# A change to a kernel

A Trainium2 kernel in raw Bass. Each change is traced through the code before it is run; then its result is given, and at the end why.

## The inputs

From the reference program:

~~~python
D_MODEL = 1024
BATCH = 1
SEQ = 256
DEPTH = 2
MEM_LEN = 256
EPS = 1e-6
D_FF = 2816
CONV_WIDTH = 3
CONV_CH = D_MODEL // 2
SWA_HEADS = 8
SWA_KV_HEADS = 2
SWA_HEAD_DIM = 64
WINDOW = 128
MOBA_HEADS = 8
MOBA_KV_HEADS = 4
MOBA_HEAD_DIM = D_MODEL // MOBA_HEADS
MOBA_BLOCK = 256
MOBA_TOPK = 3
MOBA_Q_CHUNK = 16
REL_BUCKETS = 32
REL_MAX_DIST = 128
REL_HEADS = SWA_HEADS
XA_HEADS = 4
XA_HEAD_DIM = 128
XA_W = XA_HEADS * XA_HEAD_DIM
N_EVEN = (DEPTH + 1) // 2
N_ODD = DEPTH // 2
SWA_Q_W = SWA_HEADS * SWA_HEAD_DIM
SWA_KV_W = SWA_KV_HEADS * SWA_HEAD_DIM
EVEN_IN = 3 * CONV_CH + SWA_Q_W + 2 * SWA_KV_W
EVEN_MIX = CONV_CH + SWA_Q_W
MOBA_Q_W = MOBA_HEADS * MOBA_HEAD_DIM
MOBA_KV_W = MOBA_KV_HEADS * MOBA_HEAD_DIM
ODD_IN = MOBA_Q_W + 2 * MOBA_KV_W
DEPTH_2 = 1
CHUNK = 64
D_PLE = 256
D_CONV = 512
CONV_WIDTH_2 = 31
N_HEADS_GLA = 4
D_GLA_K = 256
D_GLA_V = 512
HEAD_K = D_GLA_K // N_HEADS_GLA
HEAD_V = D_GLA_V // N_HEADS_GLA
GATE_RANK = 16
GATE_TAU = 16.0
def setup_inputs(seed=0):
    out = dict(first_inputs(seed))
    for name, value in second_inputs(seed + 1).items():
        if name != "x":
            out[name + "_2"] = value
    return out
def setup_inputs(seed=0):
    import zlib
    import numpy as np
    out = dict(_drawn_inputs(seed))
    spreads = {}
    factors = {'ffn1_norm': 3.516,
     'ev_sinks': 4.247,
     'xa_norm': 8.0,
     'mem_norm': 8.0,
     'ffn2_norm': 5.214,
     'conv_b_2': 3.878,
     'conv_ln_g_2': 3.096,
     'conv_ln_b_2': 8.0,
     'gate_b_2': 3.905,
     'gla_norm_2': 3.432,
     'ffn2_norm_2': 3.567,
     'ple_norm_2': 7.155}
    for name, (base, spread) in spreads.items():
        noise = np.random.default_rng([zlib.crc32(name.encode()), seed]).standard_normal(out[name].shape)
        drawn = base * np.exp(spread * noise) if base else spread * noise
        out[name] = __import__('jax').numpy.asarray(drawn.astype(out[name].dtype))
    for name, factor in factors.items():
        out[name] = (out[name] * factor).astype(out[name].dtype)
    return out
~~~

## The kernel

This version passes the check below. Parts that the changes do not touch are left out, as marked.

~~~python
from contextlib import ExitStack
import numpy as np
import concourse.bass as bass
from concourse import mybir
P = 128
T = 256
NT = T // P
D = 1024
KD = D // P
FF = 2816
UC = 256
BLOCK = 512
NB = 6
LAST_FF = 5 * BLOCK
HALF = 1024
# ... lines 16 to 27 left out
RAW = 3
SPL = 6
# ... lines 30 to 36 left out
CONV_STRIPS = P // CONV_GROUP
# ... lines 38 to 49 left out
VECTORS, COL_OF, _at = [], {}, 0
# ... lines 51 to 57 left out
    COL_OF[_name] = _at
# ... lines 59 to 81 left out
def build(nc, a, out):
    units = []
# ... lines 84 to 107 left out
    def ffn(gate, up, down):
        ffns.append((len(units), gate, up, down))
        ffn_units(gate, up, down)
# ... lines 111 to 160 left out
    n_half = 2 * len(units)
    landed, in_slot = [], [0] * RAW
    for u, (kind, _) in enumerate(units):
        in_slot[u % RAW] += 32 if kind in (PAIRED, BOTH) else 16
        landed.append(in_slot[u % RAW])
    with ExitStack() as ctx:
        def sb(name, shape, dt=F32):
            return ctx.enter_context(nc.sbuf_tensor(name, shape, dt))
        raw = sb("raw", [P, RAW, 2 * HALF])
        w_hi = sb("w_hi", [P, SPL, HALF], F32R)
        w_lo = sb("w_lo", [P, SPL, HALF], F32R)
        x = sb("x", [P, NT, D])
        xT = sb("xT", [P, KD, 2, T], F32R)
        xT_hi, xT_lo = xT[:, :, 0, :], xT[:, :, 1, :]
# ... lines 175 to 193 left out
        table = sb("table", [8, 32])
        bank = ctx.enter_context(nc.psum_tensor("bank", [P, 8, 512], F32))
# ... lines 196 to 210 left out
        mem_in = arena[:, 8192:10240].rearrange("p (t d) -> p t d", t=NT)
# ... lines 212 to 256 left out
        groups_of_pair = 2 * CONV_STRIPS
        strips = [arena[:, at:at + groups_of_pair * STRIP].rearrange("p (g c) -> p g c", c=STRIP) for at in (7268, 2120)]
        def tap_weights(tile):
            m = (memT_lo if tile >= 2 else memT_hi)[:, :, :].rearrange("p k t -> p (k t)").bitcast(F32)
            return m[:, (tile % 2) * HALF:(tile % 2 + 1) * HALF].rearrange("p (j c) -> p j c", c=CONV_GROUP)
# ... lines 262 to 274 stand in the diff
            k_nat_psum k_nat_ready glu_ready glu_stored first_strips_loaded second_strips_loaded conv_psum conv_evac o_square gated pair_summed mean_psum var_in var_psum gate_ready gate_added with_gain last_d first_guess pool_root ple_rstd_ready final_sq_ready final_rstd_ready act_result dve_result""".split()
        sem = {n: ctx.enter_context(nc.semaphore(n)) for n in names}
        raw_ready = [ctx.enter_context(nc.semaphore(f"raw_ready{i}")) for i in range(RAW)]
        block = ctx.enter_context(nc.Block())
        def d_bank(t, n):
# ... lines 280 to 286 left out
        def raw_half(v):
            kind = units[v // 2][0]
            slot = raw[:, (v // 2) % RAW, :]
            hi, lo = w_hi[:, v % SPL, :], w_lo[:, v % SPL, :]
            if kind in (ROWS, WIDE, BOTH):
                return slot[:, (v % 2) * HALF:(v % 2 + 1) * HALF], hi, lo
            if kind == COLS:
                src = slot.rearrange("p (k f) -> p k f", k=KD)[:, :, (v % 2) * P:(v % 2 + 1) * P]
                return src, *(m.rearrange("p (k f) -> p k f", k=KD) for m in (hi, lo))
            if kind == PAIRED:
                src = slot.rearrange("p (h k i d) -> p i k h d", k=KD, h=2, i=2)[:, v % 2]
# ... lines 298 to 305 stand in the diff
            return 8 + 12 * (b - 1) if b else 0
        out_rows = out[0].rearrange("(t p) d -> p t d", p=P)
        @block.sync
        def _(sp):
            def load_x(n):
                part = slice(n * UC, (n + 1) * UC)
                sp.dma_start(x[:, :, part], a["x"][0].rearrange("(t p) d -> p t d", p=P)[:, :, part])\
                    .then_inc(sem[f"x{n}_loaded"], 16)
            def load(u, src, i=None):
                slot = u % RAW
                if u >= RAW:
                    ready = 2 * (u - RAW) + 2
                    sp.wait_ge(sem["lo_ready"], ready if i is None else ready + LOOP_HALVES * i)
                kind = units[u][0]
                if kind == RANK:
                    dst = raw[:, slot, 0:HALF].rearrange("p (k f) -> p k f", k=KD)
                elif kind == PAIRED:
                    for h in range(2):
                        dst = raw[:, slot, h * HALF:(h + 1) * HALF].rearrange("p (k c) -> p k c", k=KD)
                        sp.dma_start(dst, src[:, :, h, :]).then_inc(raw_ready[slot], 16)
                    return
                elif kind == BOTH:
                    dst = raw[:, slot, :].rearrange("p (k w f) -> p w k f", k=4, w=2)
                    for n in range(2):
                        sp.dma_start(dst[:, n], src[n]).then_inc(raw_ready[slot], 16)
                    return
                elif kind == ROWS:
                    dst = raw[:, slot, :].rearrange("p (s n) -> p s n", s=2)
                elif kind == WIDE:
                    dst = raw[:, slot, :].rearrange("p (k f) -> p k f", k=4)
                else:
                    dst = raw[:, slot, :].rearrange("p (k f) -> p k f", k=KD)
                if u == 0:
                    sp.dma_start(col_rows[0:FIRST_ROWS, 0, :], rows_of_vector(a["ffn1_norm"]))\
# ... lines 340 to 350 stand in the diff
                    sp.dma_start(dst[:, 2:4, :], src[:, 2:4, :]).then_inc(raw_ready[slot], 16)
                    for n in range(2, 4):
                        load_x(n)
                    return
                sp.dma_start(dst, src).then_inc(raw_ready[slot], 16)
            u = 0
            done = 0
            while u < len(units):
                if done < len(ffns) and u == ffns[done][0]:
# ... lines 360 to 384 stand in the diff
                    load(u, units[u][1])
                    u += 1
            for n in range(2):
                sp.wait_ge(sem["act_result"], n + 1)
                part = slice(n * 512, (n + 1) * 512)
                sp.dma_start(out_rows[:, 0, part], result[:, 0, part]).then_inc(sem["out_stored"], 16)
            for n, part in enumerate((slice(512, 768), slice(768, D))):
                sp.wait_ge(sem["dve_result"], n + 1)
                sp.dma_start(out_rows[:, 1, part], result[:, 1, part]).then_inc(sem["out_stored"], 16)
            sp.wait_ge(sem["out_stored"], 16 * 6)
        @block.gpsimd
        def _(pool):
# ... lines 397 to 404 left out
            with nc.allow_non_contiguous_dma(reason="1024 values by channel"):
                pool.dma_start(cols[:, FIRST_ROWS:FIRST_COLS], a["mem_norm"].rearrange("(k p) -> p k", p=P))\
                    .then_inc(sem["mem_gain_loaded"], 16)
            pool.wait_ge(sem["table_loaded"], 16)
            starts = bucket_starts()
            for b in range(32):
                lo, hi = 256 - starts[b + 1], 256 - starts[b]
# ... lines 412 to 416 left out
            for name, n, at in VECTORS[2:]:
                if name != "conv_w_2":
                    pool.dma_start(col_rows[at % P:at % P + n, at // P, :], rows_of_vector(a[name]))\
                        .then_inc(sem["vectors_loaded"], 16)
            first_taps = COL_OF["first_taps"] - 2 * P
            pool.dma_start(col_rows[first_taps:first_taps + CONV_TAPS, 2, :], a["conv_w_2"][0, :, 0:P])\
                .then_inc(sem["vectors_loaded"], 16)
            pool.wait_ge(sem["rows_zero"], 1)
            for r in range(CONV_STRIPS):
                taps = a["conv_w_2"][0, r * CONV_STEPS:min((r + 1) * CONV_STEPS, CONV_TAPS), :]
                n = taps.shape[0] * (4 * P // CONV_GROUP)
                pool.dma_start(col_rows[0:n, 1, r * CONV_GROUP:(r + 1) * CONV_GROUP],
                               taps.rearrange("j (s c) -> (j s) c", c=CONV_GROUP)).then_inc(sem["vectors_loaded"], 16)
# ... lines 430 to 504 left out
        def _(act):
            c = Counter(act, sem)
            v_next = [0]
            def split(i=None, v=None):
                v = v_next[0] if v is None else v
                if v >= n_half:
                    return
                slot = (v // 2) % RAW
                if v % 2 == 0 or v == 1:
                    need = landed[v // 2]
                    act.wait_ge(raw_ready[slot], need if i is None else need + 16 * LOOP_HALVES // 2 // RAW * i)
                if v >= SPL:
                    need = v - SPL + 1
                    act.wait_ge(sem["half_done"], need if i is None else need + LOOP_HALVES * i)
                src, hi, _ = raw_half(v)
                act.activation(hi, src, ACT.Copy).then_inc(sem["hi_ready"], 1)
                if i is None:
                    v_next[0] += 1
# ... lines 523 to 533 left out
            def xT_his(gain, hi, by_bank=False, ks=range(KD)):
                for k in ks:
                    if by_bank:
                        if k % 2 == 0:
                            c.next("xT_psum")
                        src = bank[:, 2 + k % 4 // 2, (k % 2) * T:(k % 2 + 1) * T]
                    else:
                        c.next("xT_psum")
                        src = bank[:, k, 0:T]
                    last = act.activation(hi[:, k, :], src, ACT.Copy, scale=gain_of(gain, k))
                    if not by_bank or k % 2:
                        last.then_inc(sem["xT_hi_ready"], 1)
            def norm(gain):
                xT_his(gain, xT_hi, ks=range(4))
                c.next("residual", 3)
                mean_square(0)
                c.next("residual")
# ... lines 551 to 557 stand in the diff
                gate_at = 4 if b else 6
                def silu():
# ... lines 560 to 565 stand in the diff
                    for t in range(NT):
                        act.activation(act_gate[:, t, 0:n], bank[:, t, 0:n], ACT.Silu, scale=rstd[:, t:t + 1])\
                            .then_inc(sem["gate_done"], 1)
                def hidden_high(tiles, src_tiles):
                    act.wait_ge(sem["hid_T_ready"], plus(f.b0 + b + (1 if b == NB - 1 and tiles.start else 0), 1))
                    act.activation(hid_hi[:, tiles, :], hid_T[:, src_tiles, :], ACT.Copy).then_inc(sem["hidden_hi_ready"], 1)
                if first is not None:
                    first()
                for n in range(n_splits):
# ... lines 575 to 580 stand in the diff
                        hidden_high(slice(4, 6), slice(0, 2))
                if after is not None:
                    after()
                if i is None:
                    v_next[0] = base + n_splits
            def memory_squares():
                act.wait_ge(sem["mem_loaded"], 16)
                for t in range(NT):
                    mean_square(t, mem_in, mem_sq)
            def memory_scale():
                c.next("mem_rstd_ready")
                for t in range(NT):
                    act.activation(mem_in[:, t, :], mem_in[:, t, :], ACT.Copy, scale=mem_rstd[:, t:t + 1])\
                        .then_inc(sem["mem_normed"], 1)
# ... lines 595 to 606 stand in the diff
                    ffn_block(f, 1, first=memory_squares)
                    def memory_part(part):
                        act.wait_ge(sem["mem_gain_loaded"], 16)
                        xT_his(COL_OF["mem"], memT_hi, by_bank=True, ks=range(4 * part, 4 * part + 4))
                    ffn_block(f, 2, first=memory_scale, after=lambda: memory_part(0))
                    ffn_block(f, 3, after=lambda: memory_part(1))
                    ffn_block(f, 4)
                else:
                    with act.Fori(0, NB - 3) as i:
                        ffn_block(f, 1, i)
                    ffn_block(f, NB - 2)
                ffn_block(f, NB - 1)
                assert v_next[0] == f.v0 + FFN_HALVES + LEAD - 1
            def evac(n, dst, b, func=ACT.Copy, src=None):
                act.wait_ge(sem["half_done"], n)
                src = bank[:, b, :] if src is None else src
                act.activation(dst, src, func).then_inc(sem["nat_sb"], 1)
            def evac_nat(n, dst, b, func=ACT.Copy):
# ... lines 625 to 638 left out
            def evac_q(n, b):
                act.wait_ge(sem["half_done"], n)
                act.activation(q_sb[:, 2 * b:2 * b + 2, :], halves(bank[:, b, :]), ACT.Copy).then_inc(sem["q_ready"], 1)
# ... lines 642 to 656 left out
            def probT_copies(groups, which):
                for g in range(len(groups)):
                    c.next("probT_psum")
                    if g % 2 == which:
                        act.activation(probT[:, g, :], bank[:, PROBT_BANK[g], :], ACT.Copy)\
                            .then_inc(sem["probT_even"], 1)
            def y_hi(n_banks, dst):
                for n in range(n_banks):
# ... lines 665 to 696 stand in the diff
            evac_q(v + 2, 0)
            splits(2)
            evac_q(v + 4, 1)
            splits(2)
            evac(v + 6, conv_c[:, 0, :], 6)
# ... lines 702 to 705 left out
            act.activation(swa_vT, bank[:, 5, 0:T], ACT.Copy).then_inc(sem["vT_ready"], 1)
            splits(1)
            c.next("v_psum")
            for t in range(NT):
                last = act.activation(swa_v[:, t, :], bank[:, 7, t * P:(t + 1) * P], ACT.Copy,
# ... lines 711 to 713 left out
            for _ in range(4):
# ... lines 715 to 729 left out
            for n in range(2):
                act.wait_ge(sem["conv_ready"], n + 1)
                act.activation(yT_hi[:, 2 * n:2 * n + 2, :], halves(conv_y[:, n, :]), ACT.Copy).then_inc(sem["y_hi_ready"], 1)
# ... lines 733 to 782 left out
            def second_squares():
# ... lines 784 to 786 left out
                act.dma_start(gain_row[:, :], a["final_norm_2"].rearrange("(a n) -> a n", a=1).to_broadcast([P, D]))\
                    .then_inc(sem["gain_loaded"], 16)
# ... lines 789 to 813 left out
            def strip_loads(pair, name):
                act.wait_ge(sem["glu_stored"], 16 * (pair + 1))
                first = 0 if pair else CONV_STRIPS
# ... lines 817 to 840 left out
            act.activation(k_nat, bank[:, 4, :], ACT.Copy).then_inc(sem["k_nat_ready"], 1)
# ... lines 842 to 865 left out
            for n in range(4):
# ... lines 867 to 872 left out
                act.activation(yT_hi[:, n, :], conv_acc[:, n, :], ACT.Copy).then_inc(sem["y_hi_ready"], 1)
# ... lines 874 to 882 left out
            def square(t, c0, c1, part):
                act.wait_ge(sem["gate_added"], part + 1)
                act.activation(squares[:, t, c0:c1], x[:, t, c0:c1], ACT.Square, scale=1.0 / 32,
                               accum_out=final_sq[:, part:part + 1]).then_inc(sem["final_sq_ready"], 1)
# ... lines 887 to 894 left out
            act.wait_ge(sem["half_done"], n_half)
# ... lines 896 to 910 left out
            for n, part in enumerate(parts):
                act.wait_ge(sem["act_result"], 3 + n)
                act.dma_start(out_rows[:, 1, part], result[:, 1, part]).then_inc(sem["out_stored"], 16)
        @block.vector
        def _(dve):
            c = Counter(dve, sem)
            v_next = [0]
# ... lines 918 to 920 left out
            def split(i=None, v=None):
                v = v_next[0] if v is None else v
                if v >= n_half:
                    return
                dve.wait_ge(sem["hi_ready"], v + 1 if i is None else v + 1 + LOOP_HALVES * i)
                src, hi, lo = raw_half(v)
                dve.tensor_tensor(lo, src, hi.bitcast(F32), ALU.subtract).then_inc(sem["lo_ready"], 1)
                if i is None:
                    v_next[0] += 1
# ... lines 930 to 944 left out
            def rstd_of_both(done="dve_step"):
                c.next("mean_sq", 2)
                rsqrt(rstd, mean_sq, small[:, 4:6], small[:, 6:8], done)
# ... lines 948 to 977 left out
            def first_norm():
                dve.wait_ge(sem["gain_loaded"], 16)
                for t in range(NT):
                    for n in range(2):
                        part = slice(n * 512, (n + 1) * 512)
# ... lines 983 to 987 left out
                link(dve.tensor_tensor(rstd, rstd, first_rstd, ALU.mult), "late_rstd_ready")
# ... lines 989 to 995 left out
            def residual_part(t, n, scale):
                part = x[:, t, n * 512:(n + 1) * 512]
# ... lines 998 to 1005 left out
            def hidden_product(f, b, i):
                n = UC if b == NB - 1 else BLOCK
                done = 8 if b and b < NB - 1 else (4 if b else 8)
                dve.wait_ge(sem["half_done"], f.v0 + first_half(b) + done if i is None
                            else f.v0 + first_half(b) + done + LOOP_HALVES * i)
                for t in range(NT):
                    ready = 2 * (f.b0 + b) + t + 1
                    dve.wait_ge(sem["gate_done"], ready if i is None else ready + 2 * i)
                    up = bank[:, t, UC:2 * UC] if b == NB - 1 else bank[:, 2 + t, :]
                    dve.scalar_tensor_tensor(hidden[:, t, 0:n], up, rstd[:, t:t + 1], act_gate[:, t, 0:n],
                                             ALU.mult, ALU.mult).then_inc(sem["hidden_ready"], 1)
                ready = 2 * (f.b0 + b) + 2
                dve.wait_ge(sem["hidden_ready"], ready if i is None else ready + 2 * i)
            def hidden_transposes(b, rows):
                g = 32
                n_tiles = 2 if b == NB - 1 else 4
# ... lines 1022 to 1026 left out
                                             by_block[q * g:(q + 1) * g, c_, :, 0:n_tiles, :])
                if rows[-1] == 3:
                    last.then_inc(sem["hid_T_ready"], 1)
            def hidden_low(f, b, i):
                ready = f.b0 + b + 1
                dve.wait_ge(sem["hidden_hi_ready"], ready if i is None else ready + i)
# ... lines 1033 to 1043 stand in the diff
                if late:
                    second_norm()
                if b:
                    hidden_low(f, b - 1, i)
                n = 1
                if b == NB - 1:
                    for n in range(1, 4):
                        split(i, base + n)
                    hidden_product(f, b, i)
                    hidden_transposes(b, (0, 1, 2, 3))
                    split(i, base + 4)
                    hidden_low(f, b, i)
                    for n in range(5, 8):
                        split(i, base + n)
                    if before_residual is not None:
                        before_residual()
                    add_residual(0.5, between=lambda: split(i, base + 8))
# ... lines 1061 to 1066 stand in the diff
                    hidden_transposes(b, (0, 1))
                    if b:
                        split(i, base + 9)
                    hidden_transposes(b, (2, 3))
                    for n in range(10, n_splits):
                        split(i, base + n)
                if after is not None:
                    after()
                if i is None:
                    v_next[0] = base + n_splits
# ... lines 1077 to 1087 stand in the diff
                    ffn_block(f, 1, after=memory_rstd)
                    def memory_part(part):
                        dve.wait_ge(sem["mem_gain_loaded"], 16)
                        xT_los(COL_OF["mem"], memT_hi, memT_lo, by_bank=True, ks=range(4 * part, 4 * part + 4))
                    ffn_block(f, 2, after=lambda: memory_part(0))
                    ffn_block(f, 3, after=lambda: memory_part(1))
                    ffn_block(f, 4)
                else:
                    with dve.Fori(0, NB - 2) as i:
                        ffn_block(f, 1, i)
                ffn_block(f, NB - 1, before_residual=vector_columns if n_ffn[0] == 1 else None)
                return f.v0 + FFN_HALVES
            def halves(m):
                return m.rearrange("p (s t) -> p s t", s=2)
            def logits(groups, sinks, biased):
                for g, (t, heads, nk) in enumerate(groups):
                    c.next("scores")
                    nh = len(heads)
                    m = slice(4 * g, 4 * g + nh)
# ... lines 1107 to 1144 left out
            def y_lo(n_banks, dst):
                for n in range(n_banks):
                    c.next("y_hi_ready")
                    lo, src, hi = dst(n)
                    dve.tensor_tensor(lo, src, hi.bitcast(F32), ALU.subtract).then_inc(sem["y_lo_ready"], 1)
            def memory_rstd():
                c.next("mean_sq", 2)
                rsqrt(mem_rstd, mem_sq, small[:, 4:6], small[:, 6:8], done="mem_rstd_ready")
            def vector_columns():
                c.next("vectors_psum")
                link(dve.tensor_copy(cols[:, FIRST_COLS:N_COLS], bank[:, 2, FIRST_COLS:N_COLS]))
                g, final = COL_OF["ffn1_2"], COL_OF["final"]
# ... lines 1157 to 1173 stand in the diff
            for n in range(2):
                link(dve.memset(conv_v[:, n, 0:2], 0.0))
            dve.wait_ge(sem["sinks_loaded"], 16)
            link(dve.tensor_scalar(neg_sink, sink, -1.0, None, ALU.mult))
            split()
# ... lines 1179 to 1184 left out
            def conv_taps(n):
                y = halves(conv_y[:, n, :])
                w = COL_OF["conv_w"]
# ... lines 1188 to 1231 left out
            end = v + 8
# ... lines 1233 to 1248 left out
            end = cross(0, end)
            norm(COL_OF["ffn2"], scale=1.0, n_done=end)
            end = ffn()
            norm(COL_OF["ffn1"] + KD, scale=0.5, n_done=end)
            end = ffn()
# ... lines 1254 to 1284 left out
            end = cross(1, v + 9)
            norm(COL_OF["ffn2"] + KD, scale=1.0, n_done=end)
            end = ffn()
            norm("both", scale=0.5, n_done=end)
            end = ffn(late=True)
# ... lines 1290 to 1386 left out
            for n in range(2):
                dve.wait_ge(sem["nat_sb"], NAT_BEFORE_2 + 7 + n)
                part = o_nat[:, :, n * T:(n + 1) * T]
                dve.tensor_tensor(part, part, g_r[:, :, n * T:(n + 1) * T], ALU.mult).then_inc(sem["gated"], 1)
# ... lines 1391 to 1399 left out
            dve.tensor_tensor(centred[:, :, :], conv_acc[:, :, :], bank[:, 1, None, 0:T].to_broadcast([P, 4, T]),
                              ALU.subtract).then_inc(sem["var_in"], 1)
# ... lines 1402 to 1430 left out
            end = ffn()
# ... lines 1432 to 1434 left out
            dve.wait_ge(sem["gain_loaded"], 32)
            link(dve.tensor_scalar(gain_row[:, :], gain_row[:, :], -ROOT_SCALE, None, ALU.mult))
            dve.wait_ge(sem["half_done"], n_half - 4)
            def gated(t, c0, c1, d):
                gate = ple_gate[:, t, c0:c1]
                dve.wait_ge(sem["gate_ready"], 2 * t + c0 // 512 + 1)
                link(dve.tensor_tensor(gate, gate, d, ALU.mult))
                dve.tensor_tensor(x[:, t, c0:c1], x[:, t, c0:c1], gate, ALU.add).then_inc(sem["gate_added"], 1)
            def with_gain(t, c0, c1, part):
                dve.wait_ge(sem["gate_added"], part + 1)
# ... lines 1445 to 1482 left out
        def _(pe):
            c = Counter(pe, sem)
            v_next = [0]
            def split_ready(v, i):
                pe.wait_ge(sem["lo_ready"], v + 1 if i is None else v + 1 + LOOP_HALVES * i)
# ... lines 1488 to 1529 left out
            def nat_unit(b, xs):
                v = take()
                split_ready(take(), None)
                slot = v % SPL
# ... lines 1534 to 1564 left out
                        last.then_inc(sem["xT_psum"], 1)
            def rest_of_x():
                c.next("residual", 2)
                for t in range(NT):
                    x_transposes(t, range(4, KD))
# ... lines 1570 to 1597 left out
            def ffn(late=False, first_up=None, first_transposes=None):
                v0, b0 = 2 * ffns[n_ffn[0]][0], NB * n_ffn[0]
# ... lines 1600 to 1610 left out
                def gate_up(b, i=None, before_up=None):
                    v = v0 + first_half(b)
                    ready = 2 * (b0 + b)
                    pe.wait_ge(sem["gate_done"], ready if i is None else ready + 2 * i)
                    if b == NB - 1:
                        pe.wait_ge(sem["hidden_ready"], ready)
                    for n in range(4):
                        block_half(v + n, 0, n, i)
                    if b == NB - 1:
                        return
                    pe.wait_ge(sem["hidden_ready"], ready if i is None else ready + 2 * i)
                    if before_up is not None:
# ... lines 1623 to 1625 left out
                def down(b, i=None, v=None, between=None):
                    ready = b0 + b + 1
                    pe.wait_ge(sem["hidden_lo_ready"], ready if i is None else ready + i)
                    if b == NB - 1:
                        last_rows(v, HID, 4)
                        return
                    for s in range(4):
                        row_half(v + s, d_bank, HID, s, b == 0 and i is None and s == 0, False, i)
                        if s == 1 and between is not None:
                            between()
# ... lines 1636 to 1660 stand in the diff
                if first_up is not None:
                    first_up()
                def down_first():
                    if first_up is not None:
                        c.next("y_lo_ready")
# ... lines 1666 to 1668 left out
                if n_ffn[0] == 1:
                    for b in range(2, NB - 1):
# ... lines 1671 to 1674 left out
                else:
                    with pe.Fori(0, NB - 3) as i:
                        gate_up(2, i)
                        down(1, i, v0 + first_half(2) + 8)
                gate_up(NB - 1)
                v = v0 + first_half(NB - 1) + 4
                down(NB - 2, None, v, between=vectors if n_ffn[0] == 1 else None)
                down(NB - 1, None, v + 4)
                v_next[0] = v0 + FFN_HALVES
# ... lines 1684 to 1715 left out
            def vectors():
                pe.wait_ge(sem["hidden_ready"], 2 * (NB - 1))
                pe.wait_ge(sem["vectors_loaded"], 16 * (len(VECTORS) - 2 + CONV_STRIPS))
# ... lines 1719 to 1723 left out
            def memory(part):
                if part == 0:
                    c.next("mem_normed", 2)
                pe.wait_ge(sem["hidden_ready"], 2 * (3 + part))
                for k in range(4 * part, 4 * part + 4):
                    for t in range(NT):
                        at = (k % 2) * T + t * P
                        last = pe.transpose(bank[:, 2 + k % 4 // 2, at:at + P], mem_in[:, t, k * P:(k + 1) * P], ident[:, :])
                    if k % 2:
                        last.then_inc(sem["xT_psum"], 1)
# ... lines 1734 to 1740 left out
            def keep_busy(n):
                for _ in range(n):
                    pe.transpose(bank[:, 5, 0:P], ident[:, :], ident[:, :])
            pe.wait_ge(sem["pool_const"], 4)
            keep_busy(6)
            pe.wait_ge(sem["first_gains_loaded"], 16)
            pe.transpose(bank[:, 7, T:T + FIRST_ROWS], col_rows[0:FIRST_ROWS, 0, :], ident[0:FIRST_ROWS, 0:FIRST_ROWS])\
                .then_inc(sem["first_gains_psum"], 1)
            keep_busy(1)
            def first_transposes(part):
                pe.wait_ge(sem[f"x{part}_loaded"], 16)
                for k in (2 * part, 2 * part + 1):
# ... lines 1753 to 1762 stand in the diff
            col_unit(6, X)
            col_unit(7, X)
            pe.wait_ge(sem["scale_ready"], 1)
            for b in (4, 5):
                transposed(take(), bank[:, b, 0:T], X)
# ... lines 1768 to 1880 left out
            pe.wait_ge(sem["rank_loaded"], 16)
# ... lines 1882 to 2045 left out
~~~

## The check

Each version is built for the chip and then run in the instruction-level simulator with its race detector on. The run must end, and the outputs must be finite and agree with the reference within bounds. A version can fail by a data race, a semaphore race, a deadlock, NaN or inf, wrong values, a read of memory that it has not written, or a refusal by the build. The simulator fills memory that was never written with NaN and refuses most reads of bytes that still belong to an earlier tile.

## Change 1, to the kernel above

~~~diff
--- before.py
+++ after.py
@@ -262,13 +262,13 @@
         spread_dram = nc.dram_tensor("spread_dram", [8, 384], F32).ap()
         shift_dram = nc.dram_tensor("shift_dram", [P, 8, 512], F32).ap()
         glu_dram = nc.dram_tensor("glu_dram", [4 * P, GLU_WIDTH], F32).ap()
-        names = """vectors_loaded first_gains_loaded mem_gain_loaded first_gains_psum x0_loaded x1_loaded x2_loaded x3_loaded first0_loaded first1_loaded second_part_loaded first_hi_ready first_lo_ready mem_loaded table_loaded sinks_loaded gain_loaded rank_loaded
+        names = """vectors_loaded first_gains_loaded mem_gain_loaded first_gains_psum x0_loaded x1_loaded x2_loaded x3_loaded first0_loaded first1_loaded first2_loaded second_part_loaded first_hi_ready first_lo_ready mem_loaded table_loaded sinks_loaded gain_loaded rank_loaded
             p_loaded spread_stored spread_shifted bias_loaded out_stored
             pool_const spread_ready bias_masked gla_const rank_zero rows_zero tap_diags
             vectors_psum cols_ready
             hi_ready lo_ready half_done
             residual mean_sq mem_rstd_ready mem_normed diag_ready scale_psum scale_ready scaled xT_psum xT_hi_ready xT_lo_ready acc_ready
-            gate_done hidden_ready hid_T_ready hidden_hi_ready hidden_lo_ready late_rstd_ready
+            gate_done hidden_ready hid_T_ready hidden_hi_ready hidden_lo_ready first_rstd_ready late_rstd_ready
             q_ready proj_sb nat_sb vT_ready v_psum scores first_rows max_ready exp_ready probs_ready probT_psum probT_even probT_odd
             out_psum y_hi_ready y_lo_ready conv_v_ready conv_ready conv_tap dve_step act_step
             rank_psum decays gla_operands gla_scores score_ready kv_psum states_ready ln_ready
@@ -298,8 +298,8 @@
                 return src, *(m.rearrange("p (k h d) -> p k h d", k=KD, h=2) for m in (hi, lo))
             return slot[:, (v % 2) * 512:(v % 2 + 1) * 512], hi[:, 0:512], lo[:, 0:512]
         def first_tile(k):
-            part = slice(k * BLOCK, (k + 1) * BLOCK)
-            return raw[:, 0, part], w_hi[:, 0, part], w_lo[:, 0, part]
+            part = slice(k % 2 * BLOCK, (k % 2 + 1) * BLOCK)
+            return raw[:, 0, k * BLOCK:(k + 1) * BLOCK], w_hi[:, k // 2, part], w_lo[:, k // 2, part]
         FFN_HALVES = 8 + 12 * (NB - 2) + 10
         LOOP_HALVES = 2 * 6
         def first_half(b):
@@ -340,11 +340,8 @@
                         .then_inc(sem["first_gains_loaded"], 16)
                     for k in range(2):
                         load_x(k)
-                        if k == 0:
-                            sp.dma_start(dst[:, 0:1, :], src[:, 0:1, :]).then_inc(sem["first0_loaded"], 16)
-                            sp.dma_start(dst[:, 1:2, :], src[:, 1:2, :]).then_inc(sem["first1_loaded"], 16)
-                        else:
-                            sp.dma_start(dst[:, 2:4, :], src[:, 2:4, :]).then_inc(raw_ready[slot], 16)
+                    sp.dma_start(dst[:, 2:3, :], src[:, 2:3, :]).then_inc(sem["first2_loaded"], 16)
+                    sp.dma_start(dst[:, 3:4, :], src[:, 3:4, :]).then_inc(raw_ready[slot], 16)
                     return
                 if u == 1:
                     sp.dma_start(dst[:, 0:2, :], src[:, 0:2, :]).then_inc(sem["second_part_loaded"], 16)
@@ -360,25 +357,27 @@
                     _, gate, up, down = ffns[done]
                     done += 1
                     gate_v, up_v = (m.rearrange("(k p) f -> p k f", p=P) for m in (gate, up))
-                    first_units = 4
+                    single = 1 if u == 0 else 0
+                    first_units = 4 + 6 * single
                     for n in range(first_units):
                         load(u + n, units[u + n][1])
+                        if u == 0 and n == 5:
+                            sp.dma_start(mem_in[:, :, :], a["mem"][0].rearrange("(t p) d -> p t d", p=P))\
+                                .then_inc(sem["mem_loaded"], 16)
                     if u == 0:
-                        sp.dma_start(mem_in[:, :, :], a["mem"][0].rearrange("(t p) d -> p t d", p=P))\
-                            .then_inc(sem["mem_loaded"], 16)
                         sp.dma_start(sink, a["ev_sinks"].to_broadcast([P, 8])).then_inc(sem["sinks_loaded"], 16)
                         sp.dma_start(gain_row[:, :], a["final_norm"].rearrange("(a n) -> a n", a=1).to_broadcast([P, D]))\
                             .then_inc(sem["gain_loaded"], 16)
                         sp.wait_ge(sem["rank_zero"], 1)
                         sp.dma_start(rank_w[P - GATE_RANK:P, :], a["gate_w_up_2"][0]).then_inc(sem["rank_loaded"], 16)
-                    with sp.Fori(0, NB - 2) as i:
-                        c0 = i * BLOCK + BLOCK
+                    with sp.Fori(0, NB - 2 - single) as i:
+                        c0 = i * BLOCK + BLOCK * (1 + single)
                         for n, (w, k) in enumerate(((gate_v, 0), (gate_v, 4), (up_v, 0), (up_v, 4))):
                             load(u + first_units + n, w[:, k:k + 4, bass.ds(c0, BLOCK)], i)
                         for n in range(2):
-                            r0 = i * BLOCK + n * UC
+                            r0 = i * BLOCK + BLOCK * single + n * UC
                             load(u + first_units + 4 + n, down[bass.ds(r0, UC), :].rearrange("(s p) n -> p s n", p=P), i)
-                    for n in range(first_units + 6 * (NB - 2), FFN_HALVES // 2):
+                    for n in range(4 + 6 * (NB - 2), FFN_HALVES // 2):
                         load(u + n, units[u + n][1])
                     u += FFN_HALVES // 2
                 else:
@@ -551,7 +550,7 @@
                 mean_square(1)
                 xT_his(gain, xT_hi, ks=range(4, KD))
                 split()
-            def ffn_block(f, b, i=None, first=None, after=None, opened=0):
+            def ffn_block(f, b, i=None, first=None, after=None, behind=None):
                 base = f.v0 + first_half(b) + LEAD
                 plus = (lambda k, n: k if i is None else k + n * i)
                 n_splits = 8 if b == 0 else (9 if b == NB - 1 else 12)
@@ -560,6 +559,8 @@
                     act.wait_ge(sem["half_done"], plus(f.v0 + first_half(b) + gate_at, LOOP_HALVES))
                     if f.b0 or b:
                         act.wait_ge(sem["hidden_ready"], plus(2 * (f.b0 + b), 2))
+                    if f.b0 == 0 and b == 0:
+                        act.wait_ge(sem["first_rstd_ready"], 1)
                     if f.late and b == 0:
                         act.wait_ge(sem["late_rstd_ready"], 1)
                     n = UC if b == NB - 1 else BLOCK
@@ -575,6 +576,8 @@
                     if n == gate_at:
                         silu()
                     split(i, base + n)
+                    if behind is not None and n == behind[0]:
+                        behind[1]()
                     if n == 0 and b:
                         hidden_high(slice(0, 4), slice(0, 4))
                     if n == 4 and b == NB - 1:
@@ -595,12 +598,12 @@
             class Ffn:
                 pass
             n_ffn = [0]
-            def ffn(first=None, late=False):
+            def ffn(first=None, late=False, behind=None):
                 f = Ffn()
                 f.v0, f.b0, f.late = 2 * ffns[n_ffn[0]][0], NB * n_ffn[0], late
                 assert v_next[0] == f.v0 + LEAD
                 n_ffn[0] += 1
-                ffn_block(f, 0, first=first)
+                ffn_block(f, 0, first=first, behind=behind)
                 if n_ffn[0] == 6:
                     y_hi(1, lambda n: (yT_hi[:, 0:2, :], halves(bank[:, 5, :])))
                 if n_ffn[0] == 1:
@@ -665,32 +668,38 @@
                     c.next("out_psum")
                     d, s = dst(n)
                     act.activation(d, s, ACT.Copy).then_inc(sem["y_hi_ready"], 1)
-            with nc.allow_non_contiguous_dma(reason="32 x 8 table"):
-                act.dma_start(table[:, :], a["rel_bias"].rearrange("b h -> h b")).then_inc(sem["table_loaded"], 16)
+            first_src = units[0][1]
+            first_dst = raw[:, 0, :].rearrange("p (k f) -> p k f", k=4)
+            act.dma_start(first_dst[:, 0:1, :], first_src[:, 0:1, :]).then_inc(sem["first0_loaded"], 16)
+            act.dma_start(first_dst[:, 1:2, :], first_src[:, 1:2, :]).then_inc(sem["first1_loaded"], 16)
             act.wait_ge(sem["pool_const"], 3)
             act.activation(table_start[:, :], unit_sq[:, 0:1], ACT.Copy)
+            def first_tile_hi(k):
+                act.wait_ge(raw_ready[0] if k == 3 else sem[f"first{k}_loaded"], 16)
+                src, hi, _ = first_tile(k)
+                act.activation(hi, src, ACT.Copy).then_inc(sem["hi_ready" if k % 2 else "first_hi_ready"], 1)
+            first_tile_hi(0)
             act.wait_ge(sem["cols_ready"], 1)
             xT_his(COL_OF["ffn1"], xT_hi, ks=range(0, 2))
-            for k in range(2):
-                act.wait_ge(sem[f"first{k}_loaded"], 16)
-                src, hi, _ = first_tile(k)
-                act.activation(hi, src, ACT.Copy).then_inc(sem["hi_ready" if k else "first_hi_ready"], 1)
-            v_next[0] = 1
+            first_tile_hi(1)
             xT_his(COL_OF["ffn1"], xT_hi, ks=range(2, 4))
-            split()
+            first_tile_hi(2)
+            first_tile_hi(3)
             act.wait_ge(sem["second_part_loaded"], 16)
             src, hi, _ = raw_half(2)
             act.activation(hi, src, ACT.Copy).then_inc(sem["hi_ready"], 1)
             act.wait_ge(raw_ready[1], landed[1])
             src, hi, _ = raw_half(3)
             act.activation(hi, src, ACT.Copy).then_inc(sem["hi_ready"], 1)
-            xT_his(COL_OF["ffn1"], xT_hi, ks=range(4, KD))
             v_next[0] = 4
             split()
+            with nc.allow_non_contiguous_dma(reason="32 x 8 table"):
+                act.dma_start(table[:, :], a["rel_bias"].rearrange("b h -> h b")).then_inc(sem["table_loaded"], 16)
+            xT_his(COL_OF["ffn1"], xT_hi, ks=range(4, KD))
             def first_squares():
                 for t in range(NT):
                     mean_square(t)
-            ffn(first_squares)
+            ffn(behind=(1, first_squares))
             norm(COL_OF["mix"])
             v = v_next[0] - LEAD
             splits(3)
@@ -1033,11 +1042,9 @@
                 tiles, src = (slice(4, 6), slice(0, 2)) if b == NB - 1 else (slice(0, 4), slice(0, 4))
                 dve.tensor_tensor(hid_lo[:, tiles, :], hid_T[:, src, :], hid_hi[:, tiles, :].bitcast(F32), ALU.subtract)\
                     .then_inc(sem["hidden_lo_ready"], 1)
-            def ffn_block(f, b, i=None, late=False, first=None, after=None, before_residual=None):
+            def ffn_block(f, b, i=None, late=False, behind=None, after=None, before_residual=None):
                 base = f.v0 + first_half(b) + LEAD
                 n_splits = 8 if b == 0 else (9 if b == NB - 1 else 12)
-                if first is not None:
-                    first()
                 if late:
                     first_norm()
                 split(i, base)
@@ -1061,6 +1068,8 @@
                 else:
                     for n in range(1, 8):
                         split(i, base + n)
+                        if behind is not None and n == behind[0]:
+                            behind[1]()
                     hidden_product(f, b, i)
                     if b:
                         split(i, base + 8)
@@ -1077,11 +1086,11 @@
             class Ffn:
                 pass
             n_ffn = [0]
-            def ffn(late=False, first=None):
+            def ffn(late=False, behind=None):
                 f = Ffn()
                 f.v0, f.b0 = 2 * ffns[n_ffn[0]][0], NB * n_ffn[0]
                 n_ffn[0] += 1
-                ffn_block(f, 0, late=late, first=first)
+                ffn_block(f, 0, late=late, behind=behind)
                 if n_ffn[0] == 6:
                     y_lo(1, lambda n: (yT_lo[:, 0:2, :], halves(bank[:, 5, :]), yT_hi[:, 0:2, :]))
                 if n_ffn[0] == 1:
@@ -1157,17 +1166,21 @@
                 link(dve.tensor_tensor(both_gains, cols[:, g:g + KD], cols[:, final:final + KD], ALU.mult), "cols_ready")
             dve.wait_ge(sem["first_gains_psum"], 1)
             link(dve.tensor_copy(cols[:, 0:FIRST_ROWS], bank[:, 7, T:T + FIRST_ROWS]), "cols_ready")
+            def first_tile_lo(k):
+                dve.wait_ge(sem["hi_ready" if k % 2 else "first_hi_ready"], k // 2 + 1)
+                src, hi, lo = first_tile(k)
+                dve.tensor_tensor(lo, src, hi.bitcast(F32), ALU.subtract)\
+                    .then_inc(sem["lo_ready" if k % 2 else "first_lo_ready"], 1)
+            first_tile_lo(0)
             xT_los(COL_OF["ffn1"], xT_hi, xT_lo, ks=range(0, 2))
-            for k in range(2):
-                dve.wait_ge(sem["hi_ready" if k else "first_hi_ready"], 1)
-                src, hi, lo = first_tile(k)
-                dve.tensor_tensor(lo, src, hi.bitcast(F32), ALU.subtract).then_inc(sem["lo_ready" if k else "first_lo_ready"], 1)
-            v_next[0] = 1
+            first_tile_lo(1)
             xT_los(COL_OF["ffn1"], xT_hi, xT_lo, ks=range(2, 4))
+            first_tile_lo(2)
+            first_tile_lo(3)
+            v_next[0] = 2
             splits(3)
             xT_los(COL_OF["ffn1"], xT_hi, xT_lo, ks=range(4, KD))
-            split()
-            end = ffn(first=rstd_of_both)
+            end = ffn(behind=(1, lambda: rstd_of_both("first_rstd_ready")))
             norm(COL_OF["mix"], scale=0.5, n_done=end, q_factor=0.125)
             diagonal()
             v = v_next[0] - LEAD
@@ -1636,25 +1649,26 @@
                 def first_halves(n_half):
                     v = v0 + n_half
                     n, b = 2 * (n_half // 4) + n_half % 2, 2 * (n_half // 2 % 2)
-                    if first_transposes is not None and n_half == 0:
-                        pe.wait_ge(sem["first_lo_ready"], 1)
-                    else:
+                    by_tile = first_transposes is not None and n_half < 2
+                    if not by_tile:
                         split_ready(v, None)
-                    for t in range(NT):
-                        for kk in range(2):
-                            if b == 0 and t == 0:
+                    for kk in range(2):
+                        if by_tile:
+                            if kk == 0:
+                                pe.wait_ge(sem["first_lo_ready"], n_half + 1)
+                            else:
+                                split_ready(v, None)
+                        for t in range(NT):
+                            if b == 0 and (kk == 0 if n_half == 0 else t == 0):
                                 c.next("xT_lo_ready")
-                            if first_transposes is not None and (n_half, t, kk) == (0, 0, 1):
-                                split_ready(v, None)
                             last = block_tile(v, b, t, 2 * n + kk, kk)
                     last.then_inc(sem["half_done"], 1)
                 for n in range(8):
-                    if n == 2:
-                        if first_transposes is not None:
-                            first_transposes(2)
-                            first_transposes(3)
-                        else:
-                            rest_of_x()
+                    if n == 2 and first_transposes is None:
+                        rest_of_x()
+                    if n == 3 and first_transposes is not None:
+                        first_transposes(2)
+                        first_transposes(3)
                     first_halves(n)
                 if late:
                     c.skip("residual", 4)
@@ -1753,10 +1767,9 @@
                     for t in range(NT):
                         x_transposes(t, (k,))
             first_transposes(0)
-            keep_busy(4)
+            keep_busy(2)
             first_transposes(1)
             c.next("cols_ready")
-            keep_busy(1)
             ffn(first_transposes=first_transposes)
             two_units()
             scale_broadcast(5)
~~~

### Trace

1. Hunks in order.
- Names: adds `first2_loaded` and `first_rstd_ready`.
- `first_tile`: k = 0..3, raw at k*512, w_hi/w_lo slot k//2, column half k%2.
- SP, unit 0: loads x0, x1, tile 2 (`first2_loaded`) and tile 3 (`raw_ready[0]`).
- SP, first ffn: ten static units, `mem_in` load after unit 5, small loads after unit 9, three loop trips instead of four.
- ACT `ffn_block`/`ffn`: `behind`, and a silu wait on `first_rstd_ready`.
- ACT start: issues tiles 0 and 1 by DMA, four tile copies, table DMA later.
- DVE `ffn_block`/`ffn`: `behind`. DVE start: four tile subtractions, `v_next` 2, `splits(3)`.
- PE `first_halves`: kk outer, t inner, per-tile waits; transposes 2 and 3 move to n == 3. Fewer `keep_busy` (bank 5).

2. Tile layout. For k = 2, raw columns 1024:1536 go to w_hi[:, 1, 0:512]. For k = 3, 1536:2048 go to w_hi[:, 1, 512:1024]. `raw_half(1)` gives slot columns 1024:2048 and w slot 1, so the bytes agree. ACT's DMA destination `raw[:, 0, :]` viewed with k=4 puts chunk 0 at 0:512 and chunk 1 at 512:1024. All four chunks have one writer each.

3. Loads against waits. ACT waits `first0_loaded`, `first1_loaded` and `first2_loaded` at 16, and `raw_ready[0]` at 16 for k == 3. `landed[0]` is 16 and only the tile 3 DMA raises slot 0 before unit 3. Could unit 3's increment meet that wait? Unit 3 is issued after lo_ready >= 2*(3-3)+2 = 2, which DVE raises only after ACT's tile 3 copy. The wait has one possible source.

4. Is reuse of raw slot 0 safe for tiles 0 and 2, which raise `first_lo_ready` instead? lo_ready reaches 2 on tile 3's subtraction. The Trainium skill (TensorE: Matmul & The Clock Gate) says the Vector queue is strict FIFO; the earlier subtractions on the same engine precede it, and the semaphore goes up at completion. ACT's copies are covered by DVE's `hi_ready`/`first_hi_ready` waits: values 1, 1, 2, 2 for k = 0, 1, 2, 3, matching the increments on ACT.

5. Half numbering. ACT: tiles give hi_ready 1 and 2, halves 2 and 3 give 3 and 4, then `split()` with v_next 4 gives 5. `v_next` ends at 5, which the assertion `v_next[0] == f.v0 + LEAD` already required. DVE: lo_ready 2 after tiles, then v = 2, 3, 4, each waiting for v+1. It ends with lo_ready 5 and base 5. The removed `split()` is made up by `v_next[0] = 2`.

6. PE first halves. n_half 0: kk 0 waits first_lo_ready 1, kk 1 waits lo_ready 1. n_half 1: kk 0 waits first_lo_ready 2, kk 1 waits lo_ready 2. Each weight tile is ready at its use, and DVE's lo implies hi.
The xT waits: in n_half 0 both fall at kk == 0, so t = 0 (bank 0) has xT_lo 1 and t = 1 (bank 1) has xT_lo 2. Would a matmul to bank 1 hit the reads of transpose k = 1 there? The second wait precedes it, and DVE's subtraction there follows ACT's `xT_hi_ready`. In kk 1, k = 1 is ready already. In n_half 1 the waits 3 and 4 fall at (kk 0, t 0) and (kk 1, t 0); k = 2 and 3 are covered. n_half 2 has b = 2, banks 2 and 3, whose transposes k = 2, 3 were read before xT_lo 3 and 4. n_half 4 and 5 take waits 5 to 8 likewise. The total is eight, as before.

7. Accumulation order. Swapping t and kk interleaves two banks, b+t; per bank the k order stays 0,1,2,3,4,5,6,7. The Trainium skill's page on PSUM makes the bit clearing per bank and quadrant, so one t does not clear the other. The start flag inside `block_tile` is left out; its arguments are unchanged per tile.

8. Transposes 2 and 3 now run after n_half 2. Does that close a cycle? n_half 2 needs lo_ready 3, which DVE reaches before its `xT_los(4, KD)`. ACT has halves 2, 3 and 4 before `xT_his(4, KD)`. Neither needs PE for those. x2 and x3 are issued inside `u == 1`, with no wait. First use of k = 4 is n_half 4, after them. Banks 4 to 7 are written; bank 7's gain columns were read before `cols_ready`, which PE awaits. Bank 5's `keep_busy` output is PE's own. No cycle appears.

9. rstd. ACT does splits 5 and 6, squares both tiles, then splits 7 to 10, then silu at n == 6. Split 6 needs half_done 1. DVE does 5 and 6, waits mean_sq 2, and computes rstd. x is fully loaded by then, because ACT already waited on the transposes of k = 4..7. Formerly half_done 6 implied lo_ready 6, past rstd; now rstd follows lo 7, so that implication is gone. `act.wait_ge(sem["first_rstd_ready"], 1)` replaces it, with f.b0 == 0 only in the first ffn. DVE's own `hidden_product` reads rstd after gate_done, hence after that wait too. `rsqrt` takes `done` as with "mem_rstd_ready".

10. SP queue. Static units 4 to 9: load(5) waits lo_ready 6, load(9) waits 14. `mem_in` follows load(5). ACT awaits mem_loaded at the start of block 1, before hi of v = 13; lo 6 comes in block 0, so mem arrives. Load(9) then needs v = 13, behind memory_squares, which is satisfied. Sinks, gain and rank loads come later; the printed waits on them lie after the first ffn.
Loop trips: i = 0 gives c0 = 1024, r0 = 512, units 10..15; i = 1 gives 1536, 1024; i = 2 gives c0 = 2048, r0 = 1536, units 22..27 with 12*i on lo_ready. The remainder is range(28, 33), block 5. For later ffns single = 0: c0 = 512 first, remainder again 28.. . Slots repeat since 6 % 3 = 0.
Do `units[4..9]` hold real source slices? `ffn_units` is left out, so this stays open; a missing source would stop the build.

11. Table load. Pool waits table_loaded, and ACT now issues the table after `cols_ready`, which hangs on PE's `pool_const` 4. If the fourth `pool_const` came after Pool's table wait, there would be a hang. Those increments are in left-out lines; the constants that PE needs (ident) are natural before it. SP's `rank_zero` wait comes after load(9), far past the table's issue, so it blocks nothing needed for the table.

12. Weighing. Two unseen places carry the risk: the sources of units 4 to 9, and where `pool_const` reaches 4. The riskiest visible access is silu's read of rstd, closed by the `first_rstd_ready` wait; next is matmul into bank 1, closed by the second xT_lo wait at kk 0. The printed lines show no fault, so a pass is forecast.

Verdict before the run: it passes the check (chance of passing: 86 in 100).

### Result

The version passed the check. It also gave the right result on a Trainium2 chip.

## Why change 1 passed

A near version failed with a data race:

~~~text
PsumBankConflict: PSUM bank conflict (core 0): PE WRITE(bank) and the earlier Activation READ(bank) both use PSUM bank 1, partitions 0-31, and nothing orders them: the earlier instruction is Activation instruction #6 and engine PE is only synchronized with Activation instructions through #5.
Prior Instruction I-1014 : ACT Activation wait:S[xT_psum]>=2 out=[dt.float32r@xT_set+512:[[4096, 128], [1, 256]]] in=[dt.float32@bank_set+512:[[4096, 128], [1, 256]], 0, dt.float32@cols_set+1:[[304, 128], [1, 1]], 0] func=ActivationFunctionType.Copy  update:S[xT_hi_ready]++1
[cut]
~~~

From that version to this one:

~~~diff
--- before.py
+++ after.py
@@ -269,5 +269,5 @@
             hi_ready lo_ready half_done
             residual mean_sq mem_rstd_ready mem_normed diag_ready scale_psum scale_ready scaled xT_psum xT_hi_ready xT_lo_ready acc_ready
-            gate_done hidden_ready hid_T_ready hidden_hi_ready hidden_lo_ready late_rstd_ready
+            gate_done hidden_ready hid_T_ready hidden_hi_ready hidden_lo_ready first_rstd_ready late_rstd_ready
             q_ready proj_sb nat_sb vT_ready v_psum scores first_rows max_ready exp_ready probs_ready probT_psum probT_even probT_odd
             out_psum y_hi_ready y_lo_ready conv_v_ready conv_ready conv_tap dve_step act_step
@@ -560,4 +560,6 @@
                     if f.b0 or b:
                         act.wait_ge(sem["hidden_ready"], plus(2 * (f.b0 + b), 2))
+                    if f.b0 == 0 and b == 0:
+                        act.wait_ge(sem["first_rstd_ready"], 1)
                     if f.late and b == 0:
                         act.wait_ge(sem["late_rstd_ready"], 1)
@@ -1179,5 +1181,5 @@
             splits(3)
             xT_los(COL_OF["ffn1"], xT_hi, xT_lo, ks=range(4, KD))
-            end = ffn(behind=(1, rstd_of_both))
+            end = ffn(behind=(1, lambda: rstd_of_both("first_rstd_ready")))
             norm(COL_OF["mix"], scale=0.5, n_done=end, q_factor=0.125)
             diagonal()
@@ -1658,5 +1660,5 @@
                                 split_ready(v, None)
                         for t in range(NT):
-                            if b == 0 and t == 0:
+                            if b == 0 and (kk == 0 if n_half == 0 else t == 0):
                                 c.next("xT_lo_ready")
                             last = block_tile(v, b, t, 2 * n + kk, kk)
~~~

The tightest place is the first half on PE. With `kk` outermost, the matmuls of `n_half` 0 run as (kk 0, t 0), (kk 0, t 1), (kk 1, t 0), (kk 1, t 1). The second writes bank 1, where the transpose of k = 1 still waits for ACT and DVE to read it. `if b == 0 and (kk == 0 if n_half == 0 else t == 0):` puts both `xT_lo_ready` waits at kk 0, so value 2 is met before bank 1 is written.

The near version had `if b == 0 and t == 0:`. Its second wait came at (kk 1, t 0), after the bank 1 write. The message fits: the unordered read is ACT #6, `bank_set+512` into `xT_set+512`, the k = 1 copy, and PE is synchronized only through #5. It does not name the PE instruction; (kk 0, t 1) is likely. The base looped t outermost, so both waits preceded bank 1 there.

The rule is in the message and in the Trainium skill's PSUM page: two engines on one bank and quadrant must be ordered.

The other difference, `act.wait_ge(sem["first_rstd_ready"], 1)`, guards silu's `rstd` read: `half_done` 6 implies only `lo_ready` 6, while `rstd` now follows 7. What its absence does is not shown by this message.

The trace in hindsight. The forecast was right. Step 6 decided it: it placed the two waits at kk 0, asked about bank 1, and named the wait that comes too late in the near version. Step 9 closed the `rstd` read with the right counts (6 before, 7 now). The recount agrees: eight `xT_lo_ready` waits, `load(5)` waiting for 6 and `load(9)` for 14, loop columns 1024, 1536 and 2048, and remainder range(28, 33). Step 10 left the sources of units 4 to 9 open, and step 11 guessed where `pool_const` reaches 4 ("natural before it"). Both rest on left-out lines, and the pass settles both: the build accepted the units and nothing hung. Step 7 took the start flag inside `block_tile` as unchanged, also unseen; the correct values support it.

To carry over. When a loop over PSUM banks and a loop over contraction tiles are swapped, list the first write to each bank in the new order, and check that the wait for the last reader of that bank's earlier contents still comes before it.
